# Two-layer hybrid block: convolution, attention, pooling and spatial-gating branches, gated merges

A Trainium2 kernel in raw Bass, and a series of changes to it. Each change is traced through the code, then its result is given.

The kernel runs one instruction stream per engine and orders them with hand-placed semaphores, looping over two layers. The sync queue streams weight units into `raw`, gpsimd splits each into `whi` and `wlo`, and the tensor queue multiplies them with split activations (`hhi`, `hlo`, `bhi`, `blo`) into the two halves of `acc`, with `aux` for transposes and sums. The scalar queue squares, applies activation functions, evacuates `acc` into buffers such as `EV` and rounds high parts; the vector queue does additions, products, low parts and merges into `xm`. Counting semaphores such as `unit_split`, `unit_used`, `acc_read`, `xsq_added`, `merged`, `mix_hi` and `mix_ready` say when a buffer is filled or free. A prologue loads `x` in sixteen half-width tiles, sums their squares and normalises the first half before the layer loop starts.

## The inputs

The reference program's inputs, by name, type and shape:

~~~text
x: float32 [1, 1024, 1024]
norm_g: float32 [2, 1024]
w_in: float32 [2, 1024, 9472]
q_norm_g: float32 [2, 64]
k_norm_g: float32 [2, 64]
attn_sinks: float32 [2, 8]
pool_mix: float32 [2, 4, 128, 128]
pool_scale: float32 [2, 512]
sgu_ln_g: float32 [2, 512]
sgu_ln_b: float32 [2, 512]
sgu_w: float32 [2, 4, 128, 128]
sgu_b: float32 [2, 4, 128]
conv_w: float32 [2, 31, 512]
conv_b: float32 [2, 512]
conv_ln_g: float32 [2, 512]
conv_ln_b: float32 [2, 512]
w_branch: float32 [2, 4, 512, 1024]
w_out: float32 [2, 1024, 1024]
~~~

## The kernel

This version passes the check below. Parts that the changes do not touch are left out, as marked.

~~~python
from contextlib import ExitStack
import concourse.bass as bass
from concourse import mybir
from concourse.alu_op_type import AluOpType as ALU
F32 = mybir.dt.float32
F32R = mybir.dt.float32r
ACT = mybir.ActivationFunctionType
AX = mybir.AxisListType
ds = bass.ds
P = 128
LAYERS = 2
D = 1024
SEQ = 1024
W = 512
HD = 64
CHUNK = 64
NCHUNK = SEQ // CHUNK
KT = D // P
WT = W // P
TT = SEQ // P
HALF = 512
NQT = 4
NPAIRS = TT * 2
TAPS = 31
PADC = TAPS + 1
POOL_W = (2, 4, 8, 16)
POOL_PAD = 16
H_TILES = [(), (0, 1), (2, 3), (4, 5), (6, 7), (), (), ()]
EPS = 1e-6
SCALE = HD ** -0.5
NEG = -1e30
S_GLU, S_VS, S_U, S_QKV, S_ZC, S_MC, S_ZA, S_MA, S_P, S_ZB, S_MB, S_ZD, S_MD, S_OUT, STEPS = (
    0, 8, 12, 16, 22, 26, 42, 46, 62, 66, 70, 86, 90, 106, 122)
PAIR = STEPS // 2
def unit_bases():
    at, out = 0, {}
    for s in range(STEPS + 1):
        out[s] = at
        merge = any(a <= s < a + 16 for a in (S_MC, S_MA, S_MB, S_MD))
        at += 1 if merge and (s - S_MC) % 2 else 2
    return out
UB = unit_bases()
UNITS = UB[STEPS]
UK = 4
UW = UK * P
SLOTS = 4
RAWS = 2
WARMUP = 16
HTMP = 4
C_G = 0
C_CW = C_G + KT
C_CB = C_CW + WT * TAPS
C_CLG = C_CB + WT
C_CLB = C_CLG + WT
C_PS = C_CLB + WT
C_SINK = C_PS + WT
C_N = C_SINK + 8
MAXS, NMAX, SDIFF, PSUM_, ESINK, DEN, RDEN = range(7)
R_G, R_B, R_BS, R_QK, R_N = 0, W, 2 * W, 3 * W, 3 * W + 2 * HD
def hybrid_block(nc, x, wstream, cols, rows, sgu_wt, pool_mix, rope, ident_in, mask_in, edge_in, out):
    ctx = ExitStack()
    with ctx:
        cursor = [(nc.sbuf_base + 63) // 64 * 64]
        def place(name, shape, dt, at=None):
            n = 4
            for v in shape[1:]:
                n *= v
            if at is None:
                at = cursor[0]
                cursor[0] = at + (n + 63) // 64 * 64
                assert cursor[0] <= nc.sbuf_usable_end, (name, cursor[0], nc.sbuf_usable_end)
            return nc.alloc_sbuf_tensor_at(name, shape, dt, offset=at)
        def sem(name):
            return ctx.enter_context(nc.semaphore(name))
# ... lines 75 to 115 left out
        EV = [ev[:, p, POOL_PAD:POOL_PAD + SEQ] for p in range(2)]
# ... lines 117 to 135 left out
        acc = ctx.enter_context(nc.psum_tensor("acc", [P, 2, SEQ], F32))
        aux = ctx.enter_context(nc.psum_tensor("aux", [P, 2, SEQ], F32))
# ... lines 138 to 190 left out
        d_root = sem("d_root")
        d_normed = sem("d_normed")
        d_act = sem("d_act")
        merged = sem("merged")
        mix_hi = sem("mix_hi")
        mix_ready = sem("mix_ready")
        x_summed = sem("x_summed")
        xsq_ready = sem("xsq_ready")
        xsq_added = sem("xsq_added")
        rope_loaded = sem("rope_loaded")
        settled = sem("settled")
        block = ctx.enter_context(nc.Block())
        def used(L, s, k=0):
            return L * UNITS + (UB[s] + k)
        def settle(eng):
            eng.sem_inc(settled, 1)
        def wait_read(eng, L, s, more=0):
            eng.wait_ge(acc_read[s % 2], L * PAIR + more + (s // 2 + 2))
        @block.sync
        def _(sp):
            for n in range(2 * KT):
                t, k = n // KT, n % KT
                sp.dma_start(xm[:, k, t * HALF:(t + 1) * HALF],
                             x[k * P:(k + 1) * P, t * HALF:(t + 1) * HALF]).then_inc(x_loaded[n // 2], 16)
                if n == KT - 1:
                    for t, src in ((ident, ident_in), (allp, cols), (mask, mask_in)):
                        sp.dma_start(t[:], src).then_inc(const_loaded, 16)
                    sp.dma_start(raw[:, 0, :], wstream[0]).then_inc(raw_loaded[0], 16)
            sp.dma_start(raw[:, 1, :], wstream[1]).then_inc(raw_loaded[1], 16)
            with sp.Fori(1, LAYERS * UNITS // RAWS) as b:
                for i in range(RAWS):
                    sp.wait_ge(unit_split, b * RAWS + (i - RAWS + 1))
                    sp.dma_start(raw[:, i, :], wstream[b * RAWS + i]).then_inc(raw_loaded[i], 16)
        @block.gpsimd
        def _(pool):
            def split(i, loads, n, first):
                pool.wait_ge(raw_loaded[i % RAWS], loads * 16)
                if not first:
                    pool.wait_ge(unit_used, n - (SLOTS - 1))
                    settle(pool)
                nc.gpsimd.tensor_scalar(whi[:, i, :], raw[:, i % RAWS, :], 1.0, 0.0, ALU.mult,
                                        ALU.add).then_inc(hi_split, 1)
                pool.wait_ge(hi_split, n + 1)
                nc.gpsimd.tensor_tensor(wlo[:, i, :], raw[:, i % RAWS, :],
                                        whi[:, i, :].bitcast(F32), ALU.subtract).then_inc(unit_split, 1)
            for i in range(SLOTS):
                split(i, i // RAWS + 1, i, True)
            with pool.Fori(1, LAYERS * UNITS // SLOTS) as b:
                for i in range(SLOTS):
                    split(i, b * (SLOTS // RAWS) + (i // RAWS + 1), b * SLOTS + i, False)
        @block.tensor
        def _(pe):
            def unit(L, u, slot, kbase, p, src, first, last, halves=(0, 1), done=1):
                hi, lo = src
                pe.wait_ge(unit_split, L * UNITS + u + 1)
# ... lines 246 to 255 left out
                if done:
                    mm.then_inc(unit_used, done)
            H = (hhi, hlo)
            B = (bhi, blo)
            def project(L, s, between=None, su=0, sr=0, halves=(0, 1), mixed=None):
                p = s % 2
                pe.wait_ge(acc_read[p], L * PAIR + sr + (s // 2 + 1))
                if mixed is not None:
                    pe.wait_ge(mix_ready, L * 2 * KT + (mixed * KT + UK))
                unit(L, UB[s] + su, UB[s] % SLOTS, 0, p, H, True, False, halves)
                if between:
                    between()
                if mixed is not None:
                    pe.wait_ge(mix_ready, L * 2 * KT + (mixed * KT + KT))
                unit(L, UB[s] + 1 + su, (UB[s] + 1) % SLOTS, UK, p, H, False, True, halves)
            def projects(L, s0, n, halves=(0, 1), mixed=None):
                with pe.Fori(0, n // 2) as it:
                    for i in range(2):
                        project(L, s0 + i, None, it * 4, it, halves, mixed)
            def first_tiles(L):
                for n in range(4):
                    p, k = n // 2, n % 2
                    if k == 0:
                        pe.wait_ge(acc_read[p], L * PAIR + 1)
                    pe.wait_ge(h_ready, L * 2 * KT + (k + 1) * UK)
                    unit(L, n, n, k * UK, p, H, k == 0, k == 1, (0,), 0)
                    if n < 2:
                        (token_sums, spread)[n](L * 2 + 1, 1)
                for n, count in ((0, 1), (2, 0), (1, 2), (3, 1)):
                    p, k = n // 2, n % 2
                    pe.wait_ge(h_ready, L * 2 * KT + (KT + (k + 1) * UK))
                    unit(L, n, n, k * UK, p, H, k == 0, k == 1, (1,), count)
            def token_sums(stage, t):
                pe.wait_ge(xsq_added, stage * KT + KT)
                for n in range(TT // 2):
                    mm = nc.tensor.matmul(aux[:, 0, n:n + 1], sumsq[:, t * HALF + n * P:t * HALF + (n + 1) * P],
                                          ones[:, 0:1], start=True, stop=True)
                mm.then_inc(tok_summed, 1)
            def spread(stage, t):
                pe.wait_ge(rms_diag, stage + 1)
                nc.tensor.matmul(aux[:, 1, t * HALF:(t + 1) * HALF], ones[:],
                                 diag[:].rearrange("p n c -> p (n c)"),
                                 start=True, stop=True).then_inc(rms_spread, 1)
            def merge(L, s0, nb, attention=None):
                with pe.Fori(0, 2) as it:
                    for i in range(4):
# ... lines 302 to 312 left out
            def turn(L, n, prev):
                p = n % 2
                prev()
                for t in range(TT):
                    mm = nc.tensor.transpose(aux[:, p, t * P:(t + 1) * P],
                                             EV[p][:, t * P:(t + 1) * P], ident[:])
                mm.then_inc(turned, 1)
            def turn_v(L, j):
                def prev():
                    wait_read(pe, L, S_VS + j)
                    if j >= 2:
                        pe.wait_ge(turn_read, L * 10 + (j - 1))
                turn(L, j, prev)
            def turn_qkv(L, j):
                def prev():
                    wait_read(pe, L, S_QKV + j)
                    if j >= 2:
                        pe.wait_ge(rot_read, L * 5 + (j - 1))
                    else:
                        pe.wait_ge(sgu_read, L * 4 + 4)
                turn(L, 4 + j, prev)
            def turn_rot(L, j):
                pe.wait_ge(roped, L * 5 + (j + 1))
                for t in range(TT):
                    mm = nc.tensor.transpose(aux[:, j % 2, t * P:(t + 1) * P],
                                             rot[:, j % 2, t * P:(t + 1) * P], ident[:])
                mm.then_inc(rot_turned, 1)
            def attention(L):
                def stage(which, it, i):
                    n0 = L * KT + it * 4 + i
                    if which == 0:
# ... lines 344 to 371 left out
                return stage
            def ones_sum(src, p, done):
                for t in range(2):
                    mm = nc.tensor.matmul(aux[:, p, t * HALF:(t + 1) * HALF], ones[:],
                                          src[:, t * HALF:(t + 1) * HALF], start=True, stop=True)
                mm.then_inc(done, 1)
            def pool_mix_tile(L, j):
                pe.wait_ge(pooled_ready, L * WT + (j + 1))
                if j >= 2:
                    pe.wait_ge(ob_ready, L * WT + (j - 1))
                for t in range(2):
                    mm = nc.tensor.matmul(aux[:, j % 2, t * HALF:(t + 1) * HALF], pmix[:, j, :],
                                          pooled[:, j % 2, t * HALF:(t + 1) * HALF],
                                          start=True, stop=True)
                mm.then_inc(pool_mixed, 1)
            def sgu_mix(L, groups):
                if groups[0] == 0:
                    pe.wait_ge(vs_ready, L + 1)
                    pe.wait_ge(turn_read, L * 10 + 4)
                for g in groups:
                    if g >= 2:
                        pe.wait_ge(sgu_read, L * 4 + (g - 1))
                    for n in range(TT):
                        mm = nc.tensor.matmul(aux[:, g % 2, n * P:(n + 1) * P],
                                              vs[:, n, g * P:(g + 1) * P], sgt[:, g, :],
                                              start=True, stop=True)
                    mm.then_inc(sgu_mixed, 1)
            pe.wait_ge(consts_made, 1)
            pe.wait_ge(xsq_added, 2)
            for _ in range(WARMUP):
                nc.tensor.matmul(acc[:, 1, 0:P], ones[:], ones[:], start=True, stop=True)
            token_sums(0, 0)
            spread(0, 0)
            for k in range(KT):
                pe.wait_ge(xsq_ready, KT + k + 1)
                nc.tensor.matmul(aux[:, 1, HALF:SEQ], ones[:], EV[k % 2][:, 0:HALF],
                                 start=k == 0, stop=k == KT - 1).then_inc(x_summed, 1)
            pe.wait_ge(const_loaded, 48)
            with pe.Fori(0, LAYERS) as L:
                first_tiles(L)
                projects(L, S_GLU + 2, 6)
                for j in range(4):
                    project(L, S_VS + j, (lambda j=j: turn_v(L, j - 1)) if j else None)
                for j in range(4):
# ... lines 416 to 442 left out
                def conv_mean():
                    pe.wait_ge(conv_summed, L + 1)
                    pe.wait_ge(ob_ready, L * 4 + 4)
                    ones_sum(sumsq, 0, d_mean)
# ... lines 447 to 459 left out
        def _(act):
            def evac(L, s, dst, func, su=0):
                act.wait_ge(unit_used, L * UNITS + UB[s + 1] + su)
                nc.scalar.activation(dst, acc[:, s % 2, :], func).then_inc(acc_read[s % 2], 1)
            def take_z(L, zi, s0, i, it=0):
                act.wait_ge(z_taken, L * 12 + it * 2 + (zi * 4 + i + 1))
                evac(L, s0 + i, EV[(s0 + i) % 2], ACT.Silu, it * 4)
            def gates(L, s0, n_taken, d0=0, d1=KT):
                if n_taken:
                    act.wait_ge(z_taken, L * 12 + n_taken + 2)
                with act.Fori(d0, d1) as d:
                    act.wait_ge(acc_read[1], L * PAIR + d + (s0 // 2 + 1))
                    act.wait_ge(unit_used, L * UNITS + d * 3 + (UB[s0] + 2))
                    nc.scalar.activation(EV[0], acc[:, 0, :], ACT.Sigmoid).then_inc(acc_read[0], 1)
            def rms_stage(stage):
                act.wait_ge(tok_summed, stage + 1)
                nc.scalar.activation(rms[:], aux[:, 0, 0:TT // 2], ACT.Sqrt, bias=epst[:],
                                     scale=1.0 / D).then_inc(rms_root, 1)
            def h_rounded(stage, t, k, it=0):
                act.wait_ge(h_scaled, stage * KT + it + (k + 1))
                settle(act)
                nc.scalar.activation(hhi[:, ds(it + k, 1), t * HALF:(t + 1) * HALF], htmp[:, k % HTMP, :],
                                     ACT.Copy).then_inc(h_hi, 1)
            act.sem_inc(acc_read[0], 1)
            act.sem_inc(acc_read[1], 1)
            act.sem_inc(z_taken, 2)
            act.sem_inc(o_ready, 1)
            act.wait_ge(consts_made, 1)
            nc.scalar.activation(nsink[:, 0:1], epst[:], ACT.Sqrt)
            def x_squared(n):
                t, k = n // KT, n % KT
                act.wait_ge(x_loaded[n // 2], 32)
                if n >= 2:
                    if n < KT + 2:
                        act.wait_ge(xsq_added, n - 1)
                    else:
                        act.wait_ge(x_summed, n - 1 - KT)
                nc.scalar.activation(EV[n % 2][:, 0:HALF], xm[:, k, t * HALF:(t + 1) * HALF],
                                     ACT.Square).then_inc(xsq_ready, 1)
            for n in range(KT):
                x_squared(n)
            rms_stage(0)
            for squares, tiles_h in (((0, 1), (0, 1)), ((2, 3), (2, 3)), ((4, 5, 6, 7), (4, 5))):
                for k in squares:
                    x_squared(KT + k)
                for k in tiles_h:
                    h_rounded(0, 0, k)
            act.wait_ge(x_summed, KT)
            nc.scalar.activation(sumsq[:, HALF:SEQ], aux[:, 1, HALF:SEQ], ACT.Copy,
                                 scale=1.0 / P).then_inc(xsq_added, KT)
            for k in (6, 7):
                h_rounded(0, 0, k)
            act.wait_ge(const_loaded, 48)
            act.dma_start(out, x).then_inc(x_copied, 16)
            with act.Fori(0, LAYERS) as L:
                nc.scalar.activation(par[:], allp[:].rearrange("p l n -> p (l n)")[:, ds(L * C_N, C_N)],
                                     ACT.Copy).then_inc(par_ready, 1)
                rms_stage(L * 2 + 1)
                with act.Fori(0, KT // HTMP) as it:
                    for i in range(HTMP):
                        h_rounded(L * 2 + 1, 1, i, it * HTMP)
                act.dma_start(rowb[:], rows[ds(L, 1), :].partition_broadcast(P)).then_inc(rows_loaded, 16)
                act.dma_start(sgt[:], sgu_wt[ds(L, 1)]).then_inc(rows_loaded, 16)
                act.wait_ge(h_ready, L * 2 * KT + 2 * KT)
                act.dma_start(cosb[:], rope[0]).then_inc(rope_loaded, 16)
                act.dma_start(sinb[:], rope[1]).then_inc(rope_loaded, 16)
                with act.Fori(0, WT) as j:
                    act.wait_ge(acc_read[1], L * PAIR + j + 1)
                    act.wait_ge(unit_used, L * UNITS + j * 4 + 2)
                    nc.scalar.activation(EV[0], acc[:, 0, :], ACT.Sigmoid).then_inc(acc_read[0], 1)
                act.wait_ge(acc_read[1], L * PAIR + (S_VS // 2 + 1))
                for j in range(4):
# ... lines 532 to 534 left out
                for j in range(4):
                    evac(L, S_U + j, oc[:, j, :], ACT.Copy)
                    if j == 2:
                        act.wait_ge(sgu_var, L + 1)
                        nc.scalar.activation(st[:, 0, :], mv[:, :, 1], ACT.Sqrt,
                                             bias=epst[:]).then_inc(sgu_root, 1)
                def take_turned(j):
                    act.wait_ge(turned, L * 10 + (j + 5))
                    if j == 5:
                        nc.scalar.activation(vt[:], aux[:, 1, :], ACT.Copy).then_inc(turn_read, 1)
                        return
                    if j:
                        act.wait_ge(roped, L * 5 + j)
                    nc.scalar.activation(tok[:], aux[:, j % 2, :], ACT.Copy)
                    nc.scalar.activation(sqt[:], aux[:, j % 2, :], ACT.Square).then_inc(turn_read, 1)
                    act.wait_ge(qk_meansq, L * 5 + (j + 1))
                    nc.scalar.activation(stq[:, 1, :], stq[:, 0, :], ACT.Sqrt, bias=epst[:],
                                         scale=1.0 / HD).then_inc(qk_root, 1)
                def take_rotated(j):
                    act.wait_ge(rot_turned, L * 5 + (j + 1))
                    dst = kt[:] if j == NQT else qo[:, j, :]
                    nc.scalar.activation(dst, aux[:, j % 2, :], ACT.Copy).then_inc(rot_read, 1)
                for j in range(7):
                    if j:
                        take_turned(j - 1)
                    if j < 6:
                        act.wait_ge(turned, L * 10 + (4 if j < 2 else j + 3))
                        evac(L, S_QKV + j, EV[j % 2], ACT.Copy)
                    else:
# ... lines 564 to 566 left out
                def stage_qk(m, prev):
                    for e in range(2):
                        nc.scalar.activation(qs[:, e, :, :],
                                             qo[:, :, ds(m * P + e * CHUNK, CHUNK)], ACT.Copy)
                    nc.scalar.activation(ks[:, 0, 0:CHUNK], kt[:, ds(m * P, CHUNK)], ACT.Copy)
                    nc.scalar.activation(ks[:, 0, CHUNK:P], kt[:, ds(prev * CHUNK, CHUNK)], ACT.Copy)
                    nc.scalar.activation(ks[:, 1, :], kt[:, ds(m * P, P)], ACT.Copy).then_inc(staged, 1)
                for j in range(1, 4):
                    if j == 3:
# ... lines 576 to 580 left out
                with act.Fori(0, 2) as it:
                    for i in range(4):
# ... lines 583 to 598 left out
                        act.wait_ge(acc_read[1], L * PAIR + it * 4 + (s // 2 + 1))
                        act.wait_ge(unit_used, L * UNITS + it * 12 + (UB[s] + 2))
                        nc.scalar.activation(EV[0], acc[:, 0, :], ACT.Sigmoid).then_inc(acc_read[0], 1)
                wait_read(act, L, S_ZA - 1)
                with act.Fori(0, 2) as it:
                    for i in range(2):
                        take_z(L, 1, S_ZA, i, it)
                gates(L, S_MA, 8)
                act.wait_ge(unit_used, used(L, S_P))
                act.dma_start(pmix[:], pool_mix[ds(L, 1)]).then_inc(mix_loaded, 16)
                act.dma_start(edge[:], edge_in).then_inc(mix_loaded, 16)
                wait_read(act, L, S_P - 1)
                def take_mixed(j):
                    act.wait_ge(pool_mixed, L * WT + (j + 1))
                    nc.scalar.activation(oc[:, j, :], aux[:, j % 2, :], ACT.Copy,
                                         scale=par[:, C_PS + j:C_PS + j + 1]).then_inc(ob_ready, 1)
                for j in range(4):
                    if j >= 2:
# ... lines 617 to 635 left out
                nc.scalar.activation(conv[:, WT, PADC:PADC + SEQ], aux[:, 1, :], ACT.Sqrt,
                                     bias=epst[:], scale=1.0 / W).then_inc(d_root, 1)
                evac(L, S_ZD + 2, oc[:, 2, :], ACT.Silu)
                for j in range(WT):
                    act.wait_ge(d_normed, L * WT + (j + 1))
                    nc.scalar.activation(csq[:, j, :], conv[:, j, PADC:PADC + SEQ], ACT.Silu,
                                         bias=par[:, C_CLB + j:C_CLB + j + 1],
                                         scale=par[:, C_CLG + j:C_CLG + j + 1]).then_inc(d_act, 1)
                evac(L, S_ZD + 3, oc[:, 3, :], ACT.Silu)
                act.wait_ge(gated, L * 16 + 16)
                act.wait_ge(x_copied, 16)
                act.dma_start(xin[:], out_v).then_inc(xin_loaded, 16)
                gates(L, S_MD, 0, 0, KT - 1)
                def mix_rounded(t, d0, d1):
                    with act.Fori(d0, d1) as d:
                        act.wait_ge(merged, L * (KT + 1) + d + 1 + t)
                        settle(act)
                        nc.scalar.activation(hhi[:, ds(d, 1), t * HALF:(t + 1) * HALF],
                                             xm[:, ds(d, 1), t * HALF:(t + 1) * HALF],
                                             ACT.Copy).then_inc(mix_hi, 1)
                act.wait_ge(unit_used, used(L, S_MD + 2 * KT - 1))
                settle(act)
                mix_rounded(0, 0, KT - 2)
                gates(L, S_MD, 0, KT - 1, KT)
                mix_rounded(0, KT - 2, KT)
                mix_rounded(1, 0, KT)
                def new_x(t, i, it=0):
                    s = S_OUT + t * KT + i
                    here = xm[:, ds(it * 2 + i, 1), t * HALF:(t + 1) * HALF]
                    act.wait_ge(acc_read[i % 2], L * PAIR + it + (s // 2 + 2))
                    act.dma_start(out_v[:, ds(it * 2 + i, 1), t * HALF:(t + 1) * HALF],
                                  here).then_inc(x_stored, 16)
                    act.wait_ge(xsq_added, L * 2 * KT + it * 2 + (2 * KT + t * KT + i - 1))
                    settle(act)
                    nc.scalar.activation(EV[i % 2][:, 0:HALF], here, ACT.Square).then_inc(xsq_ready, 1)
                with act.Fori(0, KT // 2) as it:
                    for i in range(2):
# ... lines 673 to 680 left out
        def _(dve):
            def mul(out, a, b):
                return nc.vector.tensor_tensor(out, a, b, ALU.mult)
            def add(out, a, b):
                return nc.vector.tensor_tensor(out, a, b, ALU.add)
            def gate_tile(L, src, z, j_src, j_dst):
                mul(src[:, ds(j_src, 1), :], z, src[:, ds(j_src, 1), :]).then_inc(z_taken, 1)
                split_tile(src[:, ds(j_src, 1), :], j_dst)
            def split_tile(tile, j):
                dve.drain()
                nc.vector.tensor_copy(bhi[:, ds(j, 1), :], tile)
                dve.drain()
                nc.vector.tensor_tensor(blo[:, ds(j, 1), :], tile, bhi[:, ds(j, 1), :].bitcast(F32),
                                        ALU.subtract).then_inc(gated, 1)
            def rms_invert(stage):
                rms_diagonals(stage)
                rms_everywhere(stage)
            def rms_diagonals(stage):
                dve.wait_ge(rms_root, stage + 1)
                nc.vector.reciprocal(rms[:], rms[:])
                dve.drain()
                mul(diag[:], ident[:].unsqueeze(1).to_broadcast([P, TT // 2, P]),
                    rms[:].unsqueeze(2).to_broadcast([P, TT // 2, P])).then_inc(rms_diag, 1)
            def rms_everywhere(stage):
                dve.wait_ge(rms_spread, stage + 1)
                settle(dve)
            def h_scale(gains, t, k, it=0):
                nc.vector.scalar_tensor_tensor(
                    out=htmp[:, k % HTMP, :], in0=xm[:, ds(it + k, 1), t * HALF:(t + 1) * HALF],
                    scalar=allf[:, ds(gains + it + (C_G + k), 1)], in1=aux[:, 1, t * HALF:(t + 1) * HALF],
                    op0=ALU.mult, op1=ALU.mult).then_inc(h_scaled, 1)
            def h_rest(stage, t, k, it=0):
                dve.wait_ge(h_hi, stage * KT + it + (k + 1))
                here = (slice(None), ds(it + k, 1), slice(t * HALF, (t + 1) * HALF))
                nc.vector.tensor_tensor(hlo[here], htmp[:, k % HTMP, :], hhi[here].bitcast(F32),
                                        ALU.subtract).then_inc(h_ready, 1)
            def h_group(gains, stage, t, it=0):
                dve.drain()
                for k in range(HTMP + 2):
                    if k < HTMP:
                        h_scale(gains, t, k, it)
                    if k >= 2:
                        h_rest(stage, t, k - 2, it)
            def square_added(n, t, i):
                dve.wait_ge(xsq_ready, n)
                half = sumsq[:, t * HALF:(t + 1) * HALF]
                add(half, half, EV[i][:, 0:HALF]).then_inc(xsq_added, 1)
                dve.drain()
            allf = allp[:].rearrange("p l n -> p (l n)")
            def gate_loop(L, src, s0):
                with dve.Fori(0, 2) as it:
                    for i in range(2):
                        s = s0 + i
                        dve.wait_ge(acc_read[i], L * PAIR + it + (s // 2 + 2))
                        gate_tile(L, src, EV[i], it * 2 + i, it * 2 + i)
            def merge_tile(L, s0, d, tmp, done=None):
                dve.drain()
                dve.wait_ge(acc_read[0], L * PAIR + d + (s0 // 2 + 2))
                dve.wait_ge(unit_used, L * UNITS + d * 3 + (UB[s0] + 3))
                if tmp is None:
                    mul(xm[:, ds(d, 1), :], EV[0], acc[:, 1, :]).then_inc(acc_read[1], 1)
                    return
                mul(tmp, EV[0], acc[:, 1, :]).then_inc(acc_read[1], 1)
                dve.drain()
                last = add(xm[:, ds(d, 1), :], xm[:, ds(d, 1), :], tmp)
                if done is not None:
                    last.then_inc(done, 1)
            convf = conv[:].rearrange("p s t -> p (s t)")
            SW = PADC + SEQ
            def conv_merge(L, s0, j0):
                with dve.Fori(0, 2) as it:
                    for i in range(4):
# ... lines 753 to 764 left out
            for t in (ev[:, :, 0:POOL_PAD], conv[:, :, 0:PADC], sumsq[:]):
                nc.vector.memset(t, 0.0)
            nc.vector.memset(ones[:], 1.0)
            nc.vector.memset(epst[:], EPS)
            dve.drain()
            nc.vector.memset(st[:], 0.0).then_inc(consts_made, 1)
            for n in range(KT):
                square_added(n + 1, 0, n % 2)
            dve.wait_ge(const_loaded, 48)
            rms_invert(0)
            for k in range(0, KT, HTMP):
                h_group(0, 0, 0, k)
            with dve.Fori(0, LAYERS) as L:
                rms_invert(L * 2 + 1)
                with dve.Fori(0, KT // HTMP) as it:
                    h_group(L * C_N, L * 2 + 1, 1, it * HTMP)
                dve.wait_ge(par_ready, L + 1)
                nc.vector.tensor_scalar(nsink[:], par[:, C_SINK:C_SINK + 8], -1.0, None, ALU.mult)
                with dve.Fori(0, WT) as j:
                    dve.wait_ge(acc_read[0], L * PAIR + j + 2)
                    dve.wait_ge(unit_used, L * UNITS + j * 4 + 4)
                    mul(convf[:, ds(j * SW + (SW + PADC), SEQ)], acc[:, 1, :],
                        EV[0]).then_inc(acc_read[1], 1)
                for j in range(4):
                    dve.wait_ge(turned, L * 10 + (j + 1))
# ... lines 790 to 820 left out
                for g in range(4):
                    dve.wait_ge(sgu_mixed, L * 4 + (g + 1))
                    bs = rowb[:, R_BS + g * P:R_BS + (g + 1) * P].unsqueeze(1).to_broadcast([P, TT, P])
                    add(stmp[:].rearrange("p (n i) -> p n i", i=P),
                        aux[:, g % 2, :].rearrange("p (n i) -> p n i", i=P), bs).then_inc(sgu_read, 1)
                    dve.drain()
                    mul(oc[:, g, :], stmp[:], oc[:, g, :])
# ... lines 828 to 831 left out
                for j in range(5):
# ... lines 833 to 837 left out
                    nc.vector.tensor_reduce(stq[:, 0, :], sqt[:].rearrange("p (n d) -> p n d", d=HD),
                                            AX.X, ALU.add).then_inc(qk_meansq, 1)
                    dve.wait_ge(qk_root, L * 5 + (j + 1))
                    nc.vector.reciprocal(stq[:, 1, :], stq[:, 1, :])
# ... lines 842 to 854 left out
                    dve.drain()
                    add(r4[:, :, :, 1, :], f1, f2).then_inc(roped, 1)
                gate_loop(L, oc, S_ZC)
                with dve.Fori(0, 2) as it:
                    for i in range(4):
# ... lines 860 to 884 left out
                        nc.vector.tensor_copy(probt[:].rearrange("p n q -> p (n q)"),
                                              aux[:, 1, :]).then_inc(pt_ready, 1)
                        dve.wait_ge(pv_done, n0 + 1)
                        nc.vector.tensor_copy(
# ... lines 889 to 902 left out
                for j, w in enumerate(POOL_W):
# ... lines 904 to 925 left out
                    nc.vector.tensor_tensor(pooled[:, j % 2, 0:POOL_PAD], pooled[:, j % 2, 0:POOL_PAD],
                                            EV[j % 2][:, 0:POOL_PAD], ALU.subtract).then_inc(pooled_ready, 1)
                dve.wait_ge(ob_ready, L * WT + WT)
                settle(dve)
# ... lines 930 to 933 left out
                dve.drain()
                add(sumsq[:], sumsq[:], cv[3]).then_inc(conv_summed, 1)
                dve.wait_ge(d_mean, L + 1)
                for j in range(WT):
                    nc.vector.scalar_tensor_tensor(out=cv[j], in0=aux[:, 0, :], scalar=-1.0 / W,
                                                   in1=cv[j], op0=ALU.mult,
                                                   op1=ALU.add).then_inc(d_centred, 1)
                dve.wait_ge(d_squared, L * WT + 2)
                add(sumsq[:], csq[:, 0, :], csq[:, 1, :])
# ... lines 943 to 946 left out
                dve.wait_ge(d_squared, L * WT + 4)
                add(sumsq[:], sumsq[:], csq[:, 3, :]).then_inc(d_sumsq, 1)
                dve.wait_ge(d_root, L + 1)
                nc.vector.reciprocal(cv[WT], cv[WT])
# ... lines 951 to 953 left out
                nc.vector.memset(sumsq[:], 0.0)
                dve.wait_ge(unit_used, used(L, S_ZD))
                for j in range(WT):
                    wait_read(dve, L, S_ZD + j)
# ... lines 958 to 960 left out
                with dve.Fori(0, KT - 1) as d:
                    merge_tile(L, S_MD, d, cv[WT], merged)
                def mix_rest(t, d):
                    dve.wait_ge(mix_hi, L * 2 * KT + d + (t * KT + 1))
                    here = (slice(None), ds(d, 1), slice(t * HALF, (t + 1) * HALF))
                    nc.vector.tensor_tensor(hlo[here], xm[here], hhi[here].bitcast(F32),
                                            ALU.subtract).then_inc(mix_ready, 1)
                dve.drain()
                with dve.Fori(0, KT - 2) as d:
                    mix_rest(0, d)
                dve.wait_ge(acc_read[0], L * PAIR + (KT - 1 + S_MD // 2 + 2))
                dve.wait_ge(unit_used, used(L, S_MD + 2 * KT))
                for t in range(2):
                    here = (slice(None), slice(t * HALF, (t + 1) * HALF))
                    last = mul(cv[WT][here], EV[0][here], acc[:, 1, t * HALF:(t + 1) * HALF])
                    if t == 1:
                        last.then_inc(acc_read[1], 1)
                    dve.drain()
                    add(xm[:, KT - 1, t * HALF:(t + 1) * HALF], xm[:, KT - 1, t * HALF:(t + 1) * HALF],
                        cv[WT][here]).then_inc(merged, 1)
                    if t == 0:
                        mix_rest(0, KT - 2)
                        mix_rest(0, KT - 1)
                with dve.Fori(0, KT) as d:
                    mix_rest(1, d)
                def new_x(t, i, it=0, between=None):
                    s = S_OUT + t * KT + i
                    dve.wait_ge(unit_used, L * UNITS + it * 4 + UB[s + 1])
                    here = (slice(None), ds(it * 2 + i, 1), slice(t * HALF, (t + 1) * HALF))
                    add(xm[here], acc[:, i % 2, t * HALF:(t + 1) * HALF],
                        xin[here]).then_inc(acc_read[i % 2], 1)
                    if between:
                        between()
                    square_added(L * 2 * KT + it * 2 + (2 * KT + t * KT + i + 1), t, i % 2)
# ... lines 995 to 1001 left out
                    def scale_next():
                        if d == 1:
                            rms_everywhere(L * 2 + 2)
                        for k in H_TILES[d]:
                            h_scale(L * C_N + C_N, 0, k)
# ... lines 1007 to 1010 left out
def column_tiles():
    names = ["q", "k", "v", "za", "p", "zb", "u", "vs", "zc", "ga", "gb", "zd"]
    sizes = [W, P, P, W, W, W, W, W, W, W, W, W]
    at = dict(zip(names, [sum(sizes[:i]) for i in range(len(sizes))]))
    return at, sum(sizes)
def kernel(**inputs):
# ... lines 1017 to 1021 left out
    def pair_cols(base, j):
        return np.concatenate([np.arange(base + j * HD, base + (j + 1) * HD),
                               np.arange(base + (j + 4) * HD, base + (j + 5) * HD)])
    def plain(base, j):
        return np.arange(base + j * P, base + (j + 1) * P)
    def units(w):
        k = w.shape[0] // W
        return w.reshape(k, UK, P, P).transpose(0, 2, 1, 3).reshape(k, P, UW)
    perm = np.concatenate([pair_cols(0, j) for j in range(4)])
    stream = []
    for l in range(LAYERS):
        w_in, w_br, w_out = a["w_in"][l], a["w_branch"][l], a["w_out"][l]
        def proj(cols):
            stream.append(units(w_in[:, cols]))
        def merge(n):
            wb = w_br[n][perm] if n == 0 else w_br[n]
            for d in range(KT):
                proj(plain(merge0 + n * D, d))
                stream.append(units(wb[:, d * P:(d + 1) * P]))
# ... lines 1041 to 1067 left out
    def tiles(v):
        return np.moveaxis(v.reshape(*v.shape[:-1], -1, P), -1, 0)
# ... lines 1070 to 1100 left out
    args = [nc.dram_tensor(k, v.shape, mybir.dt.from_np(v.dtype), kind="ExternalInput").ap()
            for k, v in arrays.items()]
    res = nc.dram_tensor("out", (D, SEQ), F32, kind="ExternalOutput").ap()
# ... lines 1104 to 1107 left out
~~~

## The check

Each version is built for the chip and then run in the instruction-level simulator with its race detector on. The run must end, and the outputs must be finite and agree with the reference within bounds. A version can fail by a data race (a PSUM bank conflict among them), a semaphore race, a deadlock, NaN or inf, wrong values, a read of memory that it has not written, or a refusal by the build. The simulator fills memory that was never written with NaN and refuses most reads of bytes that still belong to an earlier tile.

## Change 1, to the kernel above

~~~diff
--- before.py
+++ after.py
@@ -208,14 +208,14 @@
             eng.wait_ge(acc_read[s % 2], L * PAIR + more + (s // 2 + 2))
         @block.sync
         def _(sp):
-            for n in range(2 * KT):
-                t, k = n // KT, n % KT
-                sp.dma_start(xm[:, k, t * HALF:(t + 1) * HALF],
-                             x[k * P:(k + 1) * P, t * HALF:(t + 1) * HALF]).then_inc(x_loaded[n // 2], 16)
-                if n == KT - 1:
-                    for t, src in ((ident, ident_in), (allp, cols), (mask, mask_in)):
-                        sp.dma_start(t[:], src).then_inc(const_loaded, 16)
-                    sp.dma_start(raw[:, 0, :], wstream[0]).then_inc(raw_loaded[0], 16)
+            for t, src in ((allp, cols), (ident, ident_in), (mask, mask_in)):
+                sp.dma_start(t[:], src).then_inc(const_loaded, 16)
+            sp.dma_start(raw[:, 0, :], wstream[0]).then_inc(raw_loaded[0], 16)
+            for q in range(4):
+                t, k0 = q // 2, (q % 2) * UK
+                for k in range(k0, k0 + UK):
+                    sp.dma_start(xm[:, k, t * HALF:(t + 1) * HALF],
+                                 x[k * P:(k + 1) * P, t * HALF:(t + 1) * HALF]).then_inc(x_loaded[q], 16)
             sp.dma_start(raw[:, 1, :], wstream[1]).then_inc(raw_loaded[1], 16)
             with sp.Fori(1, LAYERS * UNITS // RAWS) as b:
                 for i in range(RAWS):
@@ -384,6 +384,8 @@
                                           pooled[:, j % 2, t * HALF:(t + 1) * HALF],
                                           start=True, stop=True)
                 mm.then_inc(pool_mixed, 1)
+            pe.wait_ge(const_loaded, 48)
+            pe.wait_ge(consts_made, 1)
             def sgu_mix(L, groups):
                 if groups[0] == 0:
                     pe.wait_ge(vs_ready, L + 1)
~~~

The change issues the constant loads and `raw[:, 0, :]` first, loads `xm` in four groups that each signal `x_loaded[q]`, and adds two waits to the tensor queue. Two things are to be checked: whether every `x_loaded[n // 2]` wait in `x_squared` is met and covers the tile read, and whether the tensor queue's added `const_loaded` and `consts_made` waits can be met where they stand.

On the scalar queue, `x_squared(0)` runs `act.wait_ge(x_loaded[n // 2], 32)` on `x_loaded[0]`, then squares `xm[:, 0, 0:HALF]`. The new loop sends four loads, tiles 0 to 3 of the first half, to `x_loaded[0]`, 16 each, with no wait between them, so that semaphore climbs to 64. The Trainium skill's page "DMA: Bandwidth & Descriptors" states that completion is not FIFO per issuing engine. A count of 32 can therefore come from tiles 2 and 3 while tile 0 is still in flight; the wait does not determine which loads have landed.

A second fault follows. `q` stops at 3, so this loop gives `x_loaded[4]` nothing, and `x_squared(8)` waits there for 32. It stands behind `x_squared(0)` on the same queue, so the ambiguous wait is met first.

The tensor queue's two waits can be met. Three constant loads, issued first, add 3 × 16 = 48 to `const_loaded`, and the vector queue raises `consts_made` after its opening memsets. The version breaks at the first `x_loaded` wait, with a semaphore race.

Verdict: it fails with a semaphore race.

Result: the version failed with a semaphore race.

~~~text
SemaphoreRace: Activation (I-4674) waits for semaphore $101 x_loaded0 >= 32, which can be met by SP (I-109) (incremented it to 16), SP (I-110) (incremented it to 32) and also by SP (I-111) (incremented it to 48), SP (I-112) (incremented it to 64): on hardware the wait may pass after either.
~~~

## Change 2, to the kernel above

~~~diff
--- before.py
+++ after.py
@@ -712,15 +712,8 @@
             def h_rest(stage, t, k, it=0):
                 dve.wait_ge(h_hi, stage * KT + it + (k + 1))
                 here = (slice(None), ds(it + k, 1), slice(t * HALF, (t + 1) * HALF))
-                nc.vector.tensor_tensor(hlo[here], htmp[:, k % HTMP, :], hhi[here].bitcast(F32),
+                nc.vector.tensor_tensor(hlo[here], htmp[:, k % 2, :], hhi[here].bitcast(F32),
                                         ALU.subtract).then_inc(h_ready, 1)
-            def h_group(gains, stage, t, it=0):
-                dve.drain()
-                for k in range(HTMP + 2):
-                    if k < HTMP:
-                        h_scale(gains, t, k, it)
-                    if k >= 2:
-                        h_rest(stage, t, k - 2, it)
             def square_added(n, t, i):
                 dve.wait_ge(xsq_ready, n)
                 half = sumsq[:, t * HALF:(t + 1) * HALF]
@@ -768,16 +761,32 @@
             nc.vector.memset(epst[:], EPS)
             dve.drain()
             nc.vector.memset(st[:], 0.0).then_inc(consts_made, 1)
-            for n in range(KT):
-                square_added(n + 1, 0, n % 2)
-            dve.wait_ge(const_loaded, 48)
-            rms_invert(0)
-            for k in range(0, KT, HTMP):
-                h_group(0, 0, 0, k)
+            for n in range(2 * KT):
+                square_added(n + 1, n // KT, n % 2)
+                if n == KT + 1:
+                    rms_invert(0)
+                    h_scale(0, 0, 0)
+                    h_scale(0, 0, 1)
+                if n >= KT + 3 and n % 2:
+                    for k in (n - KT - 3, n - KT - 2):
+                        h_rest(0, 0, k)
+                    dve.drain()
+                    for k in (n - KT - 1, n - KT):
+                        h_scale(0, 0, k)
+            for k in (KT - 2, KT - 1):
+                h_rest(0, 0, k)
+            dve.drain()
             with dve.Fori(0, LAYERS) as L:
                 rms_invert(L * 2 + 1)
-                with dve.Fori(0, KT // HTMP) as it:
-                    h_group(L * C_N, L * 2 + 1, 1, it * HTMP)
+                h_scale(L * C_N, 1, 0)
+                h_scale(L * C_N, 1, 1)
+                with dve.Fori(0, KT // 2 - 1) as it:
+                    for i in range(2):
+                        h_rest(L * 2 + 1, 1, i, it * 2)
+                        dve.drain()
+                        h_scale(L * C_N, 1, i + 2, it * 2)
+                h_rest(L * 2 + 1, 1, KT - 2)
+                h_rest(L * 2 + 1, 1, KT - 1)
                 dve.wait_ge(par_ready, L + 1)
                 nc.vector.tensor_scalar(nsink[:], par[:, C_SINK:C_SINK + 8], -1.0, None, ALU.mult)
                 with dve.Fori(0, WT) as j:
~~~

The change replaces `h_group` with explicit interleavings of `square_added`, `h_scale` and `h_rest`, and has the vector queue add the second-half squares too. Two things are to be checked: whether `h_scale`, `h_rounded` and `h_rest` use the same `htmp` slot for each `k`, and whether `sumsq[:, HALF:SEQ]` and `xsq_added` receive only the updates that the other queues' waits assume.

`h_scale` writes and `h_rounded` reads `htmp[:, k % HTMP, :]` with `HTMP = 4`, while `h_rest` now reads `htmp[:, k % 2, :]`. For k = 2 the tile lies in slot 2 and `h_rest` takes slot 0, which holds tile 0. `hlo` becomes wrong, but only the comparison of final outputs shows that.

Second-half squares in `EV` now have two readers: the tensor queue, which raises `x_summed`, and the vector queue's `square_added`. For n >= 10, `x_squared(n)` waits, besides its load, only for `x_summed` at n - 9. Squares 10 to 13 are still safe: `h_rounded(0, 0, 1)` and `h_rounded(0, 0, 3)` wait for `h_scaled` counts that the vector queue raises after additions 9 and 11.

The scalar queue then runs n = 12 to 15 without an `h_rounded` between. `x_squared(14)` overwrites `EV[0]` once `x_summed` is 5, and no wait covers the vector addition reading square 12 there. The scalar copy into `sumsq[:, HALF:SEQ]`, which raises `xsq_added` by a surplus 8, stands later. The result is a data race on `EV`.

Verdict: it fails with a data race.

Result: the version failed with a data race.

~~~text
RaceCondition: Single-core race (core 0)
WRITE(ev_83) without proper synchronization with prior op READ(ev_83) which is DVE instruction #27, but this WRITE is only synchronized with DVE instructions through #26.
Prior Instruction I-5861 : DVE TensorTensor wait:S[xsq_ready]>=13 out=[dt.float32@sumsq_84_set+512:[[1024, 128], [1, 512]]] in=[dt.float32@sumsq_84_set+512:[[1024, 128], [1, 512]], dt.float32@ev_83_set+16:[[2080, 128], [1, 512]]] op=AluOpType.add  update:S[xsq_added]++1
Current Instruction I-4727 : ACT Activation wait:S[x_summed]>=5 out=[dt.float32@ev_83_set+16:[[2080, 128], [1, 512]]] in=[dt.float32@xm_51_set+6656:[[8192, 128], [1, 512]], 0, 1, 0] func=ActivationFunctionType.Square  update:S[xsq_ready]++1
~~~

## Change 3, to the kernel above

~~~diff
--- before.py
+++ after.py
@@ -966,7 +966,7 @@
                     nc.vector.tensor_tensor(hlo[here], xm[here], hhi[here].bitcast(F32),
                                             ALU.subtract).then_inc(mix_ready, 1)
                 dve.drain()
-                with dve.Fori(0, KT - 2) as d:
+                with dve.Fori(0, KT - 1) as d:
                     mix_rest(0, d)
                 dve.wait_ge(acc_read[0], L * PAIR + (KT - 1 + S_MD // 2 + 2))
                 dve.wait_ge(unit_used, used(L, S_MD + 2 * KT))
@@ -978,9 +978,7 @@
                     dve.drain()
                     add(xm[:, KT - 1, t * HALF:(t + 1) * HALF], xm[:, KT - 1, t * HALF:(t + 1) * HALF],
                         cv[WT][here]).then_inc(merged, 1)
-                    if t == 0:
-                        mix_rest(0, KT - 2)
-                        mix_rest(0, KT - 1)
+                mix_rest(0, KT - 1)
                 with dve.Fori(0, KT) as d:
                     mix_rest(1, d)
                 def new_x(t, i, it=0, between=None):
~~~

The change extends the first `mix_rest` loop to `KT - 1` tiles and moves `mix_rest(0, KT - 1)` after both halves of the last merge. Two things are to be checked: whether `mix_hi` reaches the loop's last wait without needing a later vector instruction, and whether `merged` and `mix_ready` still rise in the order that `mix_rounded` and `project` count on.

The longer loop ends with `mix_rest(0, 6)`, waiting for `mix_hi` at L * 16 + 7. The scalar queue raises six of these in `mix_rounded(0, 0, KT - 2)`, then must pass `gates(L, S_MD, 0, KT - 1, KT)`. That call asks `unit_used` for L * `UNITS` + 21 + UB[90] + 2, which is L * `UNITS` + UB[105], the count already passed before `mix_rounded`. It asks `acc_read[1]` for L * 61 + 53, seven above the 46 asked at d = 0; the seven `merge_tile` calls before the vector loop supplied them. Tile 6's copy then needs `merged` at L * 9 + 7, also supplied. No later vector instruction is involved.

`merged` still rises seven times, then once for each half of the last tile, to 9. `mix_rounded` reaches tile 7 of the first half at 8 and of the second at 9, both before `mix_rest(0, KT - 1)` waits. `mix_ready` still counts tiles 0 to 7 of half 0, then half 1, so `project`'s thresholds of 4 and 8 per half cover the same tiles. Both orders stand.

Verdict: it passes the check.

Result: the version passed the check.

## Change 4, to the kernel above

~~~diff
--- before.py
+++ after.py
@@ -45,7 +45,6 @@
 UW = UK * P
 SLOTS = 4
 RAWS = 2
-WARMUP = 16
 HTMP = 4
 C_G = 0
 C_CW = C_G + KT
@@ -194,7 +193,6 @@
         merged = sem("merged")
         mix_hi = sem("mix_hi")
         mix_ready = sem("mix_ready")
-        x_summed = sem("x_summed")
         xsq_ready = sem("xsq_ready")
         xsq_added = sem("xsq_added")
         rope_loaded = sem("rope_loaded")
@@ -208,15 +206,15 @@
             eng.wait_ge(acc_read[s % 2], L * PAIR + more + (s // 2 + 2))
         @block.sync
         def _(sp):
+            for t, src in ((allp, cols), (ident, ident_in), (mask, mask_in)):
+                sp.dma_start(t[:], src).then_inc(const_loaded, 16)
             for n in range(2 * KT):
                 t, k = n // KT, n % KT
                 sp.dma_start(xm[:, k, t * HALF:(t + 1) * HALF],
                              x[k * P:(k + 1) * P, t * HALF:(t + 1) * HALF]).then_inc(x_loaded[n // 2], 16)
                 if n == KT - 1:
-                    for t, src in ((ident, ident_in), (allp, cols), (mask, mask_in)):
-                        sp.dma_start(t[:], src).then_inc(const_loaded, 16)
-                    sp.dma_start(raw[:, 0, :], wstream[0]).then_inc(raw_loaded[0], 16)
-            sp.dma_start(raw[:, 1, :], wstream[1]).then_inc(raw_loaded[1], 16)
+                    for i in range(RAWS):
+                        sp.dma_start(raw[:, i, :], wstream[i]).then_inc(raw_loaded[i], 16)
             with sp.Fori(1, LAYERS * UNITS // RAWS) as b:
                 for i in range(RAWS):
                     sp.wait_ge(unit_split, b * RAWS + (i - RAWS + 1))
@@ -235,6 +233,13 @@
                                         whi[:, i, :].bitcast(F32), ALU.subtract).then_inc(unit_split, 1)
             for i in range(SLOTS):
                 split(i, i // RAWS + 1, i, True)
+                if i == RAWS - 1:
+                    pool.wait_ge(consts_made, 1)
+                    for n in range(KT, 2 * KT):
+                        pool.wait_ge(xsq_ready, n + 1)
+                        pool.wait_ge(xsq_added, n)
+                        nc.gpsimd.tensor_tensor(sumsq[:, HALF:SEQ], sumsq[:, HALF:SEQ],
+                                                EV[n % 2][:, 0:HALF], ALU.add).then_inc(xsq_added, 1)
             with pool.Fori(1, LAYERS * UNITS // SLOTS) as b:
                 for i in range(SLOTS):
                     split(i, b * (SLOTS // RAWS) + (i // RAWS + 1), b * SLOTS + i, False)
@@ -384,6 +389,8 @@
                                           pooled[:, j % 2, t * HALF:(t + 1) * HALF],
                                           start=True, stop=True)
                 mm.then_inc(pool_mixed, 1)
+            pe.wait_ge(const_loaded, 48)
+            pe.wait_ge(consts_made, 1)
             def sgu_mix(L, groups):
                 if groups[0] == 0:
                     pe.wait_ge(vs_ready, L + 1)
@@ -396,17 +403,8 @@
                                               vs[:, n, g * P:(g + 1) * P], sgt[:, g, :],
                                               start=True, stop=True)
                     mm.then_inc(sgu_mixed, 1)
-            pe.wait_ge(consts_made, 1)
-            pe.wait_ge(xsq_added, 2)
-            for _ in range(WARMUP):
-                nc.tensor.matmul(acc[:, 1, 0:P], ones[:], ones[:], start=True, stop=True)
             token_sums(0, 0)
             spread(0, 0)
-            for k in range(KT):
-                pe.wait_ge(xsq_ready, KT + k + 1)
-                nc.tensor.matmul(aux[:, 1, HALF:SEQ], ones[:], EV[k % 2][:, 0:HALF],
-                                 start=k == 0, stop=k == KT - 1).then_inc(x_summed, 1)
-            pe.wait_ge(const_loaded, 48)
             with pe.Fori(0, LAYERS) as L:
                 first_tiles(L)
                 projects(L, S_GLU + 2, 6)
@@ -484,32 +482,21 @@
             act.sem_inc(acc_read[1], 1)
             act.sem_inc(z_taken, 2)
             act.sem_inc(o_ready, 1)
+            act.wait_ge(const_loaded, 48)
             act.wait_ge(consts_made, 1)
-            nc.scalar.activation(nsink[:, 0:1], epst[:], ACT.Sqrt)
             def x_squared(n):
                 t, k = n // KT, n % KT
                 act.wait_ge(x_loaded[n // 2], 32)
                 if n >= 2:
-                    if n < KT + 2:
-                        act.wait_ge(xsq_added, n - 1)
-                    else:
-                        act.wait_ge(x_summed, n - 1 - KT)
+                    act.wait_ge(xsq_added, n - 1)
                 nc.scalar.activation(EV[n % 2][:, 0:HALF], xm[:, k, t * HALF:(t + 1) * HALF],
                                      ACT.Square).then_inc(xsq_ready, 1)
             for n in range(KT):
                 x_squared(n)
             rms_stage(0)
-            for squares, tiles_h in (((0, 1), (0, 1)), ((2, 3), (2, 3)), ((4, 5, 6, 7), (4, 5))):
-                for k in squares:
-                    x_squared(KT + k)
-                for k in tiles_h:
-                    h_rounded(0, 0, k)
-            act.wait_ge(x_summed, KT)
-            nc.scalar.activation(sumsq[:, HALF:SEQ], aux[:, 1, HALF:SEQ], ACT.Copy,
-                                 scale=1.0 / P).then_inc(xsq_added, KT)
-            for k in (6, 7):
+            for k in range(KT):
                 h_rounded(0, 0, k)
-            act.wait_ge(const_loaded, 48)
+                x_squared(KT + k)
             act.dma_start(out, x).then_inc(x_copied, 16)
             with act.Fori(0, LAYERS) as L:
                 nc.scalar.activation(par[:], allp[:].rearrange("p l n -> p (l n)")[:, ds(L * C_N, C_N)],
@@ -770,7 +757,6 @@
             nc.vector.memset(st[:], 0.0).then_inc(consts_made, 1)
             for n in range(KT):
                 square_added(n + 1, 0, n % 2)
-            dve.wait_ge(const_loaded, 48)
             rms_invert(0)
             for k in range(0, KT, HTMP):
                 h_group(0, 0, 0, k)
~~~

The change loads the constants first, drops the warm-up matmuls and `x_summed`, and moves the second-half additions into `sumsq` to the gpsimd queue. Two things are to be checked: whether `xsq_added` orders the vector and gpsimd additions against each reuse of `EV`, and whether the vector queue's reads of `ident` and `allp` follow `const_loaded` without a wait of its own.

Square n goes to `EV[n % 2]`, and `x_squared(n)` waits for `xsq_added` at n - 1, which means additions 0 to n - 2 are done. The vector queue makes additions 0 to 7. Gpsimd makes 8 to 15, each waiting for `xsq_ready` at n + 1 and `xsq_added` at n, so its first follows the vector queue's eighth and each later one follows its predecessor. Square 10 thus replaces square 8 in `EV[0]` only at count 9, when gpsimd has read it. The total of 16 is what `token_sums(1, 1)` asks for, and `consts_made` follows the drained memset of `sumsq`. Units 0 and 1 are split before the additions, so the tensor queue reaches that call.

Three constant loads add 48 to `const_loaded`. The scalar queue waits for 48 before `x_squared(0)`, whose square raises `xsq_ready` to 1. The vector queue's `square_added(1, 0, 0)` waits for that 1, and `rms_invert(0)`, which reads `ident`, and `h_scale`, which reads `allp` through `allf`, come behind it. Both reads are ordered.

Verdict: it passes the check.

Result: the version passed the check.

## Change 5, on top of change 4

~~~diff
--- before.py
+++ after.py
@@ -208,13 +208,13 @@
         def _(sp):
             for t, src in ((allp, cols), (ident, ident_in), (mask, mask_in)):
                 sp.dma_start(t[:], src).then_inc(const_loaded, 16)
-            for n in range(2 * KT):
-                t, k = n // KT, n % KT
-                sp.dma_start(xm[:, k, t * HALF:(t + 1) * HALF],
-                             x[k * P:(k + 1) * P, t * HALF:(t + 1) * HALF]).then_inc(x_loaded[n // 2], 16)
-                if n == KT - 1:
-                    for i in range(RAWS):
-                        sp.dma_start(raw[:, i, :], wstream[i]).then_inc(raw_loaded[i], 16)
+            sp.dma_start(raw[:, 0, :], wstream[0]).then_inc(raw_loaded[0], 16)
+            for q in range(4):
+                t, k0 = q // 2, (q % 2) * UK
+                for k in range(k0, k0 + UK):
+                    sp.dma_start(xm[:, k, t * HALF:(t + 1) * HALF],
+                                 x[k * P:(k + 1) * P, t * HALF:(t + 1) * HALF]).then_inc(x_loaded[q], 16)
+            sp.dma_start(raw[:, 1, :], wstream[1]).then_inc(raw_loaded[1], 16)
             with sp.Fori(1, LAYERS * UNITS // RAWS) as b:
                 for i in range(RAWS):
                     sp.wait_ge(unit_split, b * RAWS + (i - RAWS + 1))
@@ -233,13 +233,6 @@
                                         whi[:, i, :].bitcast(F32), ALU.subtract).then_inc(unit_split, 1)
             for i in range(SLOTS):
                 split(i, i // RAWS + 1, i, True)
-                if i == RAWS - 1:
-                    pool.wait_ge(consts_made, 1)
-                    for n in range(KT, 2 * KT):
-                        pool.wait_ge(xsq_ready, n + 1)
-                        pool.wait_ge(xsq_added, n)
-                        nc.gpsimd.tensor_tensor(sumsq[:, HALF:SEQ], sumsq[:, HALF:SEQ],
-                                                EV[n % 2][:, 0:HALF], ALU.add).then_inc(xsq_added, 1)
             with pool.Fori(1, LAYERS * UNITS // SLOTS) as b:
                 for i in range(SLOTS):
                     split(i, b * (SLOTS // RAWS) + (i // RAWS + 1), b * SLOTS + i, False)
@@ -699,15 +692,8 @@
             def h_rest(stage, t, k, it=0):
                 dve.wait_ge(h_hi, stage * KT + it + (k + 1))
                 here = (slice(None), ds(it + k, 1), slice(t * HALF, (t + 1) * HALF))
-                nc.vector.tensor_tensor(hlo[here], htmp[:, k % HTMP, :], hhi[here].bitcast(F32),
+                nc.vector.tensor_tensor(hlo[here], htmp[:, k % 2, :], hhi[here].bitcast(F32),
                                         ALU.subtract).then_inc(h_ready, 1)
-            def h_group(gains, stage, t, it=0):
-                dve.drain()
-                for k in range(HTMP + 2):
-                    if k < HTMP:
-                        h_scale(gains, t, k, it)
-                    if k >= 2:
-                        h_rest(stage, t, k - 2, it)
             def square_added(n, t, i):
                 dve.wait_ge(xsq_ready, n)
                 half = sumsq[:, t * HALF:(t + 1) * HALF]
@@ -755,15 +741,32 @@
             nc.vector.memset(epst[:], EPS)
             dve.drain()
             nc.vector.memset(st[:], 0.0).then_inc(consts_made, 1)
-            for n in range(KT):
-                square_added(n + 1, 0, n % 2)
-            rms_invert(0)
-            for k in range(0, KT, HTMP):
-                h_group(0, 0, 0, k)
+            for n in range(2 * KT):
+                square_added(n + 1, n // KT, n % 2)
+                if n == KT + 1:
+                    rms_invert(0)
+                    h_scale(0, 0, 0)
+                    h_scale(0, 0, 1)
+                if n >= KT + 3 and n % 2:
+                    for k in (n - KT - 3, n - KT - 2):
+                        h_rest(0, 0, k)
+                    dve.drain()
+                    for k in (n - KT - 1, n - KT):
+                        h_scale(0, 0, k)
+            for k in (KT - 2, KT - 1):
+                h_rest(0, 0, k)
+            dve.drain()
             with dve.Fori(0, LAYERS) as L:
                 rms_invert(L * 2 + 1)
-                with dve.Fori(0, KT // HTMP) as it:
-                    h_group(L * C_N, L * 2 + 1, 1, it * HTMP)
+                h_scale(L * C_N, 1, 0)
+                h_scale(L * C_N, 1, 1)
+                with dve.Fori(0, KT // 2 - 1) as it:
+                    for i in range(2):
+                        h_rest(L * 2 + 1, 1, i, it * 2)
+                        dve.drain()
+                        h_scale(L * C_N, 1, i + 2, it * 2)
+                h_rest(L * 2 + 1, 1, KT - 2)
+                h_rest(L * 2 + 1, 1, KT - 1)
                 dve.wait_ge(par_ready, L + 1)
                 nc.vector.tensor_scalar(nsink[:], par[:, C_SINK:C_SINK + 8], -1.0, None, ALU.mult)
                 with dve.Fori(0, WT) as j:
@@ -952,7 +955,7 @@
                     nc.vector.tensor_tensor(hlo[here], xm[here], hhi[here].bitcast(F32),
                                             ALU.subtract).then_inc(mix_ready, 1)
                 dve.drain()
-                with dve.Fori(0, KT - 2) as d:
+                with dve.Fori(0, KT - 1) as d:
                     mix_rest(0, d)
                 dve.wait_ge(acc_read[0], L * PAIR + (KT - 1 + S_MD // 2 + 2))
                 dve.wait_ge(unit_used, used(L, S_MD + 2 * KT))
@@ -964,9 +967,7 @@
                     dve.drain()
                     add(xm[:, KT - 1, t * HALF:(t + 1) * HALF], xm[:, KT - 1, t * HALF:(t + 1) * HALF],
                         cv[WT][here]).then_inc(merged, 1)
-                    if t == 0:
-                        mix_rest(0, KT - 2)
-                        mix_rest(0, KT - 1)
+                mix_rest(0, KT - 1)
                 with dve.Fori(0, KT) as d:
                     mix_rest(1, d)
                 def new_x(t, i, it=0, between=None):
~~~

The change regroups the `xm` loads, moves the second-half additions to the vector queue, replaces `h_group` with interleaved calls, and reorders `mix_rest`. Two things are to be checked: whether every `x_loaded[n // 2]` wait in `x_squared` is met and covers the tile read, and whether `h_scale`, `h_rounded` and `h_rest` use the same `htmp` slot for each `k`.

`x_squared(0)` waits for `x_loaded[0]` at 32 and then reads `xm[:, 0, 0:HALF]`. In the version it starts from, two loads of 16 make exactly 32. The new loop gives q = 0 four tiles, so `x_loaded[0]` ends at 64. The Trainium skill's page "DMA: Bandwidth & Descriptors" warns that transfers in flight on one semaphore can fill each other's count. Tiles 2 and 3 can supply the 32 while tile 0 is still being written, so the wait is ambiguous. `x_loaded[4]`, awaited by `x_squared(8)`, gets no increment from the loop.

`h_scale` and `h_rounded` use slot `k % HTMP`, `h_rest` slot `k % 2`; at k = 2 these are slots 2 and 0, so `hlo` would be wrong.

The order of calls also closes a circle: `h_rounded(0, 0, 0)` needs an `h_scale`, the first `h_scale` stands behind `square_added(9, 1, 0)`, which needs `x_squared(8)`, which stands behind `h_rounded(0, 0, 0)`. All of this lies after `x_squared(0)`, so the semaphore race is met first.

Verdict: it fails with a semaphore race.

Result: the version failed with a semaphore race.

~~~text
SemaphoreRace: Activation (I-4639) waits for semaphore $101 x_loaded0 >= 32, which can be met by SP (I-109) (incremented it to 16), SP (I-110) (incremented it to 32) and also by SP (I-111) (incremented it to 48), SP (I-112) (incremented it to 64): on hardware the wait may pass after either.
~~~
